# A change to a kernel

A Trainium2 kernel in Tile. Each change is traced through the code before it is run; then its result is given, and at the end why.

## The inputs

From the reference program:

~~~python
D_MODEL = 1024
BATCH = 1
SEQ = 256
DEPTH = 1
MEM_LEN = 256
DA_HEADS = 8
DA_DK = D_MODEL // (2 * DA_HEADS)
DA_DV = 2 * DA_DK
Q_BLOCK = 128
RET_HEADS = 4
RET_DV = D_MODEL // RET_HEADS
RET_DK = RET_DV // 2
RET_CHUNK = 128
MEM_HEADS = 4
MEM_DH = D_MODEL // MEM_HEADS
N_BRANCH = 3
BRANCH_W = D_MODEL
N_GROUPS = 4
EXPERTS_PER_GROUP = 4
N_EXPERTS = N_GROUPS * EXPERTS_PER_GROUP
EXPERT_TOPK = 2
D_FF_EXPERT = D_MODEL // 2
DEEPNORM_ALPHA = (2.0 * DEPTH) ** 0.25
DEEPNORM_BETA = (8.0 * DEPTH) ** -0.25
EPS = 1e-5
SPLIT_SIZES = (DA_HEADS * 2 * DA_DK, DA_HEADS * 2 * DA_DK, DA_HEADS * DA_DV,
               RET_HEADS * RET_DK, RET_HEADS * RET_DK, RET_HEADS * RET_DV, RET_HEADS * RET_DV,
               MEM_HEADS * MEM_DH, N_BRANCH * D_MODEL)
SPLIT_POINTS = tuple(int(v) for v in np.cumsum(SPLIT_SIZES)[:-1])
IN_WIDTH = int(sum(SPLIT_SIZES))
VALUE_SLOTS = (2, 5)
kernel_name = 'hybrid_diffattn_retention_memxattn_hmoe_deepnorm'
~~~

The reference program's inputs, by name, type and shape:

~~~text
x: float32 [1, 256, 1024]
mem: float32 [1, 256, 1024]
w_in: float32 [1, 1024, 10240]
b_gate: float32 [1, 3072]
w_mem_kv: float32 [1, 1024, 2048]
da_lambda: float32 [1, 4, 64]
da_norm_g: float32 [1, 128]
ret_gn_g: float32 [1, 1024]
ret_gn_b: float32 [1, 1024]
w_branch: float32 [1, 3, 1024, 1024]
w_o: float32 [1, 1024, 1024]
ln1_g: float32 [1, 1024]
ln1_b: float32 [1, 1024]
w_rg: float32 [1, 1024, 4]
b_rg: float32 [1, 4]
w_re: float32 [1, 1024, 16]
b_re: float32 [1, 16]
w1: float32 [1, 16, 1024, 512]
w3: float32 [1, 16, 1024, 512]
w2: float32 [1, 16, 512, 1024]
ln2_g: float32 [1, 1024]
ln2_b: float32 [1, 1024]
~~~

## The kernel

This version passes the check below. Parts that the changes do not touch are left out, as marked.

~~~python
import math
from contextlib import ExitStack
import concourse.bass as bass
import concourse.tile as tile
from concourse import mybir
from concourse._compat import with_exitstack
from concourse.masks import make_identity
F32 = mybir.dt.float32
F32R = mybir.dt.float32r
BF16 = mybir.dt.bfloat16
I32 = mybir.dt.int32
AF = mybir.ActivationFunctionType
OP = mybir.AluOpType
AX = mybir.AxisListType
PSUM = bass.MemoryType.PSUM
T, D = 256, 1024
KC = D // 128
NT = T // 128
ALPHA = 2.0 ** 0.25
EPS = 1e-5
LAM0 = 0.2
DA_H, RET_H, MEM_H = 8, 4, 4
NE = 16
FF = 512
SLOTS = 64
BIG = 1e30
RAW_BUFS = 7
HL_BUFS = 4
AHEAD = (5,) * 16
RW = (3, 4, 5)
G0 = (4, 6, 5, 7)
LO = 1
GATHER = (10, 13, 17, 21, 25, 28, 32, 34)
BACK = (37, 40, 45, 50)
BACK0 = (48, 50, 52, 56)
PROD = 8
WARM = (8, 8, 28)
FALLBACK = True
class Weights:
    def __init__(self, nc, pools, halves, plain=(), pieces={}):
        self.nc = nc
        self.raw_p, self.hl_p, self.region = pools
        self.halves = halves
        self.plain = set(plain)
        self.pieces = pieces
        self.n = 2 * len(halves)
        self.raw, self.hl, self.where = {}, {}, {}
        self.loaded = 0
        self.ready = 0
        self.copied = 0
        self.reach = self.n
        self.done = 0
        self.lent = set()
    def load(self, where=None, parts=1):
        if self.loaded == len(self.halves) or (where is not None and where not in self.lent):
            return
        i = self.loaded
        parts = self.pieces.get(i, parts)
        if where is None:
            t = self.raw_p.tile([128, 4, 512], F32, name="raw")
        else:
            t = self.region(where, [128, 4, 512], name="lraw")
        for v, src in self.halves[i]:
            d = v(t)
            n = src.shape[1]
            s = max(1, n // parts)
            for k in range(0, n, s):
                self.nc.sync.dma_start(d[:, k:k + s], src[:, k:k + s])
        self.raw[i], self.where[i] = t, where
        self.loaded += 1
    def lend(self, where):
        self.lent.add(where)
        self.load(where)
    def take_back(self, where):
        self.lent.discard(where)
    def free(self, i):
        del self.raw[i]
        self.load(self.where[i])
    def view(self, j):
        return self.raw[j // 2][:, 2 * (j % 2):2 * (j % 2) + 2, :]
    def copy(self, limit):
        while self.copied < min(self.n, self.done + self.reach) and len(self.hl) < limit and self.copied // 2 in self.raw:
            j = self.copied
            self.copied += 1
            if j // 2 in self.plain:
                continue
            hi = self.hl_p.tile([128, 2, 512], F32R, name="hi")
            lo = self.hl_p.tile([128, 2, 512], F32R, name="lo")
            self.nc.scalar.copy(hi, self.view(j))
            self.hl[j] = (hi, lo)
    def rest(self, count, eng=None):
        while self.ready < self.copied and count > 0:
            j = self.ready
            self.ready += 1
            if j // 2 in self.plain:
                continue
            count -= 1
            hi, lo = self.hl[j]
            (eng or self.nc.vector).tensor_sub(lo, self.view(j), hi)
            if j % 2 == 1:
                self.free(j // 2)
    def fill(self, limit):
        self.rest(self.n)
        while True:
            c = self.copied
            self.copy(min(limit, len(self.hl) + 1))
            self.rest(self.n)
            if self.copied == c:
                return
    def parts(self, j):
        return (self.view(j),) if j // 2 in self.plain else self.hl[j]
    def used(self, j):
        self.done = j + 1
        if j // 2 in self.plain:
            if j % 2 == 1:
                self.free(j // 2)
        else:
            del self.hl[j]
def half_views(w):
    v = w.rearrange("(k p) n -> p k n", p=128)
    n = v.shape[1]
    return [[(lambda t: t, v[:, i:i + 4, :])] for i in range(0, n, 4)]
def down_halves(w2):
    v = w2.rearrange("(k p) n -> p k n", p=128)
    return [[(lambda t: t.rearrange("p (k m) n -> p k (m n)", m=2), v[:, i:i + 2, :])] for i in range(0, 4, 2)]
# ... lines 126 to 145 left out
):
    nc = tc.nc
    ctx.enter_context(tc.manual_schedule())
    consts = ctx.enter_context(tc.tile_pool(name="consts", bufs=1))
    reg = ctx.enter_context(tc.tile_pool(name="reg", bufs=1))
    raw_p = ctx.enter_context(tc.tile_pool(name="rawp", bufs=RAW_BUFS))
    hl_p = ctx.enter_context(tc.tile_pool(name="hlp", bufs=HL_BUFS))
    work = ctx.enter_context(tc.tile_pool(name="work", bufs=2))
    tags = {"mp": ("wA", 3), "daz": ("wA", 3), "sig": ("wB", 3), "mpT": ("wB", 3), "daT": ("wC", 2), "dao": ("wC", 2),
            "daa": ("wD", 2)}
    def temp(shape, name, dt=F32):
        tag, bufs = tags[name]
        return work.tile(shape, dt, name=name, tag=tag, bufs=bufs)
    small = ctx.enter_context(tc.tile_pool(name="small", bufs=2))
    psum = ctx.enter_context(tc.tile_pool(name="psum", bufs=4, space=PSUM))
    def region(i, shape, dt=F32, name="r"):
        return reg.tile(shape, dt, name=f"{name}_{i}", tag=f"R{i}")
    def bank(tag, shape, bufs=4):
        t = psum.tile([128, 512], F32, name=tag, tag=tag, bufs=bufs)
        if shape is None:
            return t
        a, b = shape
        return t.rearrange("p (a b) -> p a b", a=a)
# ... lines 169 to 172 left out
    def block(w, c0):
        return half_views(w[:, c0:c0 + 512])
    def add(kind, g, src, c0):
        names.append((kind, g))
        halves.extend(block(src, c0))
# ... lines 178 to 199 left out
    halves += [wo_l[0], wo_r[0], wo_l[1], wo_r[1]]
    ups = [block(w1[0, e], 0) + block(w3[0, e], 0) for e in range(NE)]
    downs = [down_halves(w2[0, e]) for e in range(NE)]
    plain = []
    halves += ups[0]
    for e in range(NE):
        if e + 1 < NE:
            halves += ups[e + 1]
        plain += [len(halves) + h for h in range(2)]
        halves += downs[e]
    W = Weights(nc, (raw_p, hl_p, region), halves, plain, {len(halves) - 1: 2})
    cols_t = consts.tile([128, 24 + 8 + 8 + 1 + 16], F32, name="cols_t")
    mraw = raw_p.tile([128, KC, T], F32, name="raw")
    mv_ = memT.rearrange("(k p) t -> p k t", p=128)
    nc.sync.dma_start(mraw[:, 0:2], mv_[:, 0:2])
    W.load(parts=2)
    for k in range(2, KC, 2):
        nc.sync.dma_start(mraw[:, k:k + 2], mv_[:, k:k + 2])
    W.load(parts=2)
    xraw = raw_p.tile([128, KC, T], F32, name="raw")
    nc.sync.dma_start(xraw, xT.rearrange("(k p) t -> p k t", p=128))
    for _ in range(RAW_BUFS - 4):
        W.load()
    nc.scalar.dma_start(cols_t, cols)
    lam_t = temp([128, 4, 64], "daz")
    nc.scalar.dma_start(lam_t, bass.AP(tensor=da_lambda.tensor, offset=da_lambda.offset, ap=[[0, 128], [1, 256]]))
    br_t = consts.tile([128, 20], F32, name="br_t")
    nc.scalar.dma_start(br_t, bass.AP(tensor=b_r.tensor, offset=b_r.offset, ap=[[0, 128], [1, 20]]))
    def split_to(hi, lo, src, step):
        n = src.shape[1]
        for k in range(0, n, step):
            nc.scalar.copy(hi[:, k:k + step], src[:, k:k + step])
            nc.vector.tensor_sub(lo[:, k:k + step], src[:, k:k + step], hi[:, k:k + step])
    junk = consts.tile([128, 128], F32, name="junk")
    nc.gpsimd.memset(junk, 1.0)
    nc.scalar.activation(junk[:, 0:1], junk[:, 0:1], AF.Exp)
    mh = region(2, [128, KC, T], F32R, "mh")
    ml = region(3, [128, KC, T], F32R, "ml")
    split_to(mh[:, 0:2], ml[:, 0:2], mraw[:, 0:2], 2)
    W.fill(1)
    split_to(mh[:, 2:4], ml[:, 2:4], mraw[:, 2:4], 2)
    W.fill(2)
    split_to(mh[:, 4:8], ml[:, 4:8], mraw[:, 4:8], 2)
    W.fill(4)
    xh = region(0, [128, KC, T], F32R, "xh")
    xl = region(1, [128, KC, T], F32R, "xl")
    split_to(xh, xl, xraw, 2)
    del mraw, xraw
    W.load()
    W.load()
    W.fill(HL_BUFS)
    ident = consts.tile([128, 128], F32, name="ident")
    make_identity(nc, ident)
    fold = consts.tile([128, SLOTS], F32, name="fold")
    nc.vector.tensor_add(fold, ident[:, 0:SLOTS], ident[:, SLOTS:128])
    ident_r = consts.tile([128, 128], F32R, name="ident_r")
    nc.vector.tensor_copy(ident_r, ident)
    dist = reg.tile([128, 384], F32, name="dist", tag="dist")
    nc.gpsimd.iota(dist[:, 0:256], pattern=[[-1, 256]], base=128, channel_multiplier=1, allow_small_or_imprecise_dtypes=True)
    nc.gpsimd.affine_select(out=dist[:, 0:256], in_=dist[:, 0:256], pattern=[[-1, 256]], compare_op=OP.is_ge,
                            fill=BIG, base=128, channel_multiplier=1)
    nc.gpsimd.tensor_copy(dist[:, 256:384], dist[:, 128:256])
    rel = temp([128, 256], "daa")
    nc.gpsimd.iota(rel, pattern=[[1, 256]], base=0, channel_multiplier=-1, allow_small_or_imprecise_dtypes=True)
    nc.gpsimd.affine_select(out=rel, in_=rel, pattern=[[1, 256]], compare_op=OP.is_ge, fill=1e5, base=0,
                            channel_multiplier=-1)
    decay = reg.tile([128, RET_H, 256], F32, name="decay", tag="sel")
    for h in range(RET_H):
        nc.scalar.activation(decay[:, h, :], rel, AF.Exp, scale=math.log(1.0 - 2.0 ** (-5.0 - h)))
    before = consts.tile([128, 128], BF16, name="before")
    nc.gpsimd.memset(before, 1.0)
    nc.gpsimd.affine_select(out=before, in_=before, pattern=[[1, 128]], compare_op=OP.is_gt, fill=0.0, base=0,
                            channel_multiplier=-1)
    ones = consts.tile([128, 128], BF16, name="ones")
    nc.gpsimd.memset(ones, 1.0)
    lower = consts.tile([128, 4, 4], F32, name="lower")
    nc.gpsimd.memset(lower, 1.0)
    nc.gpsimd.affine_select(out=lower, in_=lower, pattern=[[1, 4], [-1, 4]], compare_op=OP.is_gt, fill=0.0, base=0,
                            channel_multiplier=0)
    mhalf = consts.tile([128, 2], F32, name="mhalf")
    nc.gpsimd.memset(mhalf, -0.5)
    slot1 = consts.tile([128, SLOTS], F32, name="slot1")
    nc.gpsimd.iota(slot1, pattern=[[1, SLOTS]], base=1, channel_multiplier=0, allow_small_or_imprecise_dtypes=True)
    lprod = temp([128, 2, 64], "daT")
    nc.vector.tensor_mul(lprod, lam_t[:, 0:4:2, :], lam_t[:, 1:4:2, :])
    lsum = small.tile([128, 2], F32, name="lsum", bufs=1)
    nc.vector.reduce_sum(lsum, lprod, axis=AX.X)
    lexp = small.tile([128, 2], F32, name="lexp", bufs=1)
    nc.scalar.activation(lexp, lsum, AF.Exp)
    neglam = consts.tile([128, 1], F32, name="neglam")
    nc.vector.tensor_sub(neglam, lexp[:, 1:2], lexp[:, 0:1])
    nc.vector.tensor_scalar(neglam, neglam, -LAM0, None, op0=OP.add)
    mm = {}
    def stationary(j, first, hi, lo, ah, al, k0):
        if first:
            mm[j // 4] = [bank("mm", (2, 256)) for _ in range(2)]
        for kk in range(2):
            k = k0 + kk
            for c in range(4):
                p = mm[j // 4][c // 2][:, c % 2, :]
                cs = slice(c * 128, c * 128 + 128)
                for i, (w, a) in enumerate(((hi, ah), (hi, al), (lo, ah))):
                    nc.tensor.matmul(p, w[:, kk, cs], a[:, k, :], start=(k == 0 and i == 0 and c % 2 == 0),
                                     stop=(k == KC - 1 and i == 2), skip_group_check=True)
    def moving(j, first, hi, lo, ah, al, k0):
        if first:
            mm[j // 4] = [bank("mm", None) for _ in range(2)]
        for kk in range(2):
            k = k0 + kk
            for t in range(NT):
                p = mm[j // 4][t]
                ts = slice(t * 128, t * 128 + 128)
                for i, (w, a) in enumerate(((hi, ah), (lo, ah), (hi, al))):
                    nc.tensor.matmul(p, a[:, k, ts], w[:, kk, :], start=(k == 0 and i == 0),
                                     stop=(k == KC - 1 and i == 2))
    R = {}
    R["mk"] = region(4, [128, KC, T], name="mk")
    R["mq"] = region(6, [128, KC, T], name="mq")
    R["mv"] = region(5, [128, NT, D], name="mv")
    def copy_out(dst, src, scale, eng):
        if eng == 0:
            nc.scalar.activation(dst, src, AF.Copy, scale=scale)
        elif scale == 1.0:
            nc.vector.tensor_copy(dst, src)
        else:
            nc.vector.tensor_scalar(dst, src, scale, None, op0=OP.mult)
    def evac_T(key, g, banks, scale):
        for i, p in enumerate(banks):
            c = 4 * g + 2 * i
            copy_out(R[key][:, c:c + 2, :], p, scale, i)
    def evac_rows(key, g, banks):
        for t, p in enumerate(banks):
            copy_out(R[key][:, t, 512 * g:512 * g + 512], p, 1.0, t)
    def evac(kind, g, banks):
# ... lines 334 to 358 left out
        elif kind[0] == "b":
            n = int(kind[1])
            for i, p in enumerate(banks):
                c = slice(4 * g + 2 * i, 4 * g + 2 * i + 2)
                if n == 2:
                    nc.vector.tensor_mul(R["merged"][:, c, :], R["gate"][:, c, :], p)
                else:
                    s = temp([128, 2, 256], "sig")
                    nc.vector.tensor_mul(s, R["gate"][:, c, :], p)
                    nc.vector.tensor_add(R["merged"][:, c, :], R["merged"][:, c, :], s)
                if n == 1:
                    nc.scalar.copy(R["oh"][:, c, :], R["merged"][:, c, :])
                    nc.vector.tensor_sub(R["ol"][:, c, :], R["merged"][:, c, :], R["oh"][:, c, :])
    side = {}
    def at(slot, f, *a):
        side.setdefault(slot, []).append((f, a))
    def rsqrt_eps(dst, src, scale=1.0):
        nc.vector.tensor_scalar(dst, src, scale, EPS, op0=OP.mult, op1=OP.add)
        nc.gpsimd.tensor_tensor(dst, dst, mhalf[:, 0:dst.shape[1]], op=OP.pow)
    M = {}
    def mem_scores(h, t):
        if t == 0:
            M[h, "s"] = bank("sd", (2, 256))
        for i in range(2):
            nc.tensor.matmul(M[h, "s"][:, t, :], R["mq"][:, 2 * h + i, t * 128:t * 128 + 128],
                             R["mk"][:, 2 * h + i, :], start=(i == 0), stop=(i == 1))
    def mem_max(h):
        s = M[h, "s"]
        st = M[h, "st"] = small.tile([128, 4, 2], F32, name="mst")
        nc.vector.reduce_max(st[:, 0, :], s, axis=AX.X)
        nc.vector.tensor_scalar(st[:, 1, :], st[:, 0, :], -1.0, None, op0=OP.mult)
    def mem_exp(h):
        s, st = M.pop((h, "s")), M[h, "st"]
        p = M[h, "p"] = temp([128, 2, 256], "mp")
        for t in range(NT):
            nc.scalar.activation(p[:, t, :], s[:, t, :], AF.Exp, bias=st[:, 1, t:t + 1], accum_out=st[:, 2, t:t + 1])
    def mem_norm(h):
        p, st = M[h, "p"], M.pop((h, "st"))
        nc.vector.reciprocal(st[:, 3, :], st[:, 2, :])
        for t in range(NT):
            nc.vector.tensor_scalar(p[:, t, :], p[:, t, :], st[:, 3, t:t + 1], None, op0=OP.mult)
    def mem_transpose(h):
        p = M.pop((h, "p"))
        b = bank("sd", (2, 256))
        for m in range(2):
            for t in range(NT):
                nc.tensor.transpose(b[:, m, t * 128:t * 128 + 128], p[:, t, m * 128:m * 128 + 128], ident)
        pT = temp([128, 2, 256], "mpT")
        nc.scalar.copy(pT, b)
        M[h, "pT"] = pT
    def mem_av(h, e):
        if e == 0:
            M[h, "y"] = bank("sd", (2, 256))
        for m in range(2):
            c = 256 * h + 128 * e
            nc.tensor.matmul(M[h, "y"][:, e, :], R["mv"][:, m, c:c + 128], M[h, "pT"][:, m, :],
                             start=(m == 0), stop=(m == 1))
        if e == 1:
            y = M.pop((h, "y"))
            if h == 0:
                R["ym"] = region(7, [128, KC, T], name="ym")
            nc.vector.tensor_copy(R["ym"][:, 2 * h:2 * h + 2, :], y)
    A = {}
    slopes = [2.0 ** (-8.0 * (h + 1.0) / DA_H) for h in range(DA_H)]
    def da_scores(h):
        s = [bank("sd", None) for _ in range(2)]
        for c in range(2):
            ps = slice(64 * c, 64 * c + 64)
            nc.tensor.matmul(s[c][:, 0:256], R["dq"][ps, h, 128:256], R["dk"][ps, h, :], start=True, stop=True)
        for c in range(2):
            ps = slice(64 * c, 64 * c + 64)
            nc.tensor.matmul(s[c][:, 256:384], R["dq"][ps, h, 0:128], R["dk"][ps, h, 0:128], start=True, stop=True)
        z = temp([128, 2, 384], "daz")
        for c in range(2):
            nc.vector.scalar_tensor_tensor(z[:, c, :], dist, -slopes[h], s[c][:, 0:384], op0=OP.mult, op1=OP.add)
        A[h, "z"] = z
    def da_max(h):
        z = A[h, "z"]
        st = A[h, "st"] = small.tile([128, 4, 4], F32, name="dst")
        nc.vector.reduce_max(st[:, 0, 0:2], z[:, :, 0:256], axis=AX.X)
        nc.vector.reduce_max(st[:, 0, 2:4], z[:, :, 256:384], axis=AX.X)
        nc.vector.tensor_scalar(st[:, 1, :], st[:, 0, :], -1.0, None, op0=OP.mult)
    def da_exp(h):
        z, st = A[h, "z"], A[h, "st"]
        for i in range(4):
            ks = slice(0, 256) if i < 2 else slice(256, 384)
            nc.scalar.activation(z[:, i % 2, ks], z[:, i % 2, ks], AF.Exp, bias=st[:, 1, i:i + 1],
                                 accum_out=st[:, 2, i:i + 1])
    def da_combine(h):
        z, st = A.pop((h, "z")), A.pop((h, "st"))
        nc.vector.reciprocal(st[:, 3, :], st[:, 2, :])
        nc.vector.tensor_scalar(st[:, 0, 0:4:2], st[:, 3, 1:4:2], neglam, None, op0=OP.mult)
        a = temp([128, 384], "daa")
        for t, ks in ((0, slice(0, 256)), (1, slice(256, 384))):
            nc.vector.tensor_scalar(a[:, ks], z[:, 1, ks], st[:, 0, 2 * t:2 * t + 1], None, op0=OP.mult)
            nc.vector.scalar_tensor_tensor(a[:, ks], z[:, 0, ks], st[:, 3, 2 * t:2 * t + 1], a[:, ks],
                                           op0=OP.mult, op1=OP.add)
        A[h, "a"] = a
    def da_transpose(h):
        a = A.pop((h, "a"))
        b = bank("sd", None)
        for i in range(3):
            nc.tensor.transpose(b[:, i * 128:i * 128 + 128], a[:, i * 128:i * 128 + 128], ident)
        aT = temp([128, 384], "daT")
        nc.scalar.copy(aT, b[:, 0:384])
        A[h, "aT"] = aT
    def da_av(h):
        aT = A.pop((h, "aT"))
        vs = slice(128 * h, 128 * h + 128)
        b = bank("sd", None)
        nc.tensor.matmul(b[:, 0:128], aT[:, 256:384], R["dv"][:, 0, vs], start=True, stop=True)
        for m in range(2):
            nc.tensor.matmul(b[:, 128:256], aT[:, 128 * m:128 * m + 128], R["dv"][:, m, vs], start=(m == 0),
                             stop=(m == 1))
        st = small.tile([128, 2], F32, name="dss")
        for t in range(NT):
            nc.scalar.activation(junk, b[:, 128 * t:128 * t + 128], AF.Square, accum_out=st[:, t:t + 1])
        A[h, "av"], A[h, "ss"] = b, st
    def da_rms(h):
        rs = A[h, "rs"] = small.tile([128, 2], F32, name="drs")
        rsqrt_eps(rs, A.pop((h, "ss")), 1.0 / 128)
    def da_scale(h):
        b, rs = A.pop((h, "av")), A.pop((h, "rs"))
        o = A[h, "o"] = temp([128, 2, 128], "dao")
        for t in range(NT):
            nc.vector.tensor_scalar(o[:, t, :], b[:, 128 * t:128 * t + 128], rs[:, t:t + 1], None, op0=OP.mult)
    def da_out(h):
        o = A.pop((h, "o"))
        b = bank("sd", None)
        for t in range(NT):
            nc.tensor.transpose(b[:, 128 * t:128 * t + 128], o[:, t, :], ident)
        if h == 0:
            R["yd"] = region(6, [128, KC, T], name="yd")
        nc.vector.tensor_scalar(R["yd"][:, h, :], b[:, 0:256], cols_t[:, 40:41], 1.0 - LAM0, op0=OP.mult, op1=OP.mult)
    G = {}
    def ret_scores(h):
        b = bank("sd", None)
        nc.tensor.matmul(b[:, 0:256], R["rk"][:, h, 0:128], R["rq"][:, h, :], start=True, stop=True)
        nc.tensor.matmul(b[:, 256:384], R["rk"][:, h, 128:256], R["rq"][:, h, 128:256], start=True, stop=True)
        s = temp([128, 384], "daa")
        nc.vector.tensor_mul(s[:, 0:256], b[:, 0:256], decay[:, h, :])
        nc.vector.tensor_mul(s[:, 256:384], b[:, 256:384], decay[:, h, 0:128])
        G[h, "s"] = s
    def ret_av(h):
# ... lines 503 to 508 left out
        mv = G[h, "mv"] = small.tile([128, 2, 2], F32, name="bnm")
        rs = G[h, "rs"] = small.tile([128, 2], F32, name="bnr")
        for t in range(NT):
            bs = small.tile([128, 6], F32, name="bns")
# ... lines 513 to 516 left out
    def ret_norm(h):
        b, mv, rs = G.pop((h, "av")), G.pop((h, "mv")), G.pop((h, "rs"))
        o = G[h, "o"] = temp([128, 2, 256], "mp")
        for t in range(NT):
            nc.vector.tensor_scalar(o[:, t, :], b[:, t, :], mv[:, t, 0:1], rs[:, t:t + 1], op0=OP.subtract,
                                    op1=OP.mult)
    def ret_out(h):
        o = G.pop((h, "o"))
        b = bank("sd", (2, 256))
        for e in range(2):
            for t in range(NT):
                nc.tensor.transpose(b[:, e, t * 128:t * 128 + 128], o[:, t, e * 128:e * 128 + 128], ident)
        if h == 0:
            R["yr"] = region(7, [128, KC, T], name="yr")
        for e in range(2):
            c = 2 * h + e
            nc.scalar.activation(R["yr"][:, c, :], b[:, e, :], AF.Identity, scale=cols_t[:, 24 + c:25 + c],
                                 bias=cols_t[:, 32 + c:33 + c])
    def late_loads():
        R["xt"] = region(5, [128, NT, D], name="xt")
        nc.gpsimd.dma_start(R["xt"], x[0].rearrange("(t p) d -> p t d", p=128))
        R["ln1"] = region(4, [128, 2, D], name="ln1")
        nc.gpsimd.dma_start(R["ln1"], bass.AP(tensor=ln.tensor, offset=ln.offset, ap=[[0, 128], [1, 2 * D]]))
        R["wr"] = temp([128, KC, 20], "daa")
        nc.gpsimd.dma_start(R["wr"], w_r.rearrange("(k p) n -> p k n", p=128))
    wsum = consts.tile([128, 2, 20], F32, name="wsum")
    def router_scale():
        wrg = R["wrg"] = reg.tile([128, KC, 2, 20], F32, name="wrg", tag="dist")
        for n in range(2):
            c = 41 + 8 * n
            nc.vector.tensor_mul(wrg[:, :, n, :], R["wr"], cols_t[:, c:c + 8, None].to_broadcast([128, KC, 20]))
    def router_sums():
        b = bank("sd", None)
        nc.gpsimd.memset(junk, 1.0)
        for k in range(KC):
            nc.tensor.matmul(b[:, 0:40], junk, R["wrg"][:, k].rearrange("p a n -> p (a n)"), start=(k == 0),
                             stop=(k == KC - 1))
        nc.vector.tensor_copy(wsum, b[:, 0:40].rearrange("p (a n) -> p a n", a=2))
        nc.vector.tensor_add(wsum[:, 1, :], wsum[:, 1, :], br_t)
    slot = {}
    for gi, (kind, g) in enumerate(names):
        slot[kind, g] = 4 * gi
    def done(kind, g):
        return slot[kind, g] + 4
    for h in range(MEM_H):
        s = done("mv", 0) + 4 * h if h < 2 else done("mv", 1) + 4 * (h - 2)
        at(s, mem_scores, h, 0)
        at(s + 1, mem_scores, h, 1)
# ... lines 565 to 570 left out
    for h in range(DA_H):
        s = done("dv", 0) + 3 * h if h < 4 else done("dv", 1) + 3 * (h - 4)
        for d, f in enumerate((da_scores, da_max, da_exp, da_combine, da_transpose, da_av, da_rms, da_scale, da_out)):
            at(s + d, f, h)
# ... lines 575 to 578 left out
    at(slot["b0", 0], late_loads)
    at(slot["g1", 0], router_scale)
    at(slot["g1", 0] + 2, router_sums)
    def split_y(key, k):
        if k == 0:
            R["fh"] = region(8, [128, KC, T], F32R, name="fh")
            R["fl"] = region(9, [128, KC, T], F32R, name="fl")
        src = R[key]
        nc.scalar.copy(R["fh"][:, k:k + 2, :], src[:, k:k + 2, :])
        nc.vector.tensor_sub(R["fl"][:, k:k + 2, :], src[:, k:k + 2, :], R["fh"][:, k:k + 2, :])
    for key, b in (("ym", "b2"), ("yd", "b0"), ("yr", "b1")):
        for i in range(4):
            at(slot[b, 0] - 7 + i, split_y, key, 2 * i)
    def start_group(kind, g):
# ... lines 593 to 605 left out
        elif kind == "b1":
            R["oh"] = region(0, [128, KC, T], F32R, "oh")
            R["ol"] = region(1, [128, KC, T], F32R, "ol")
    nproj = 4 * len(names)
    for j in range(nproj):
        kind, g = names[j // 4]
        first = j % 4 == 0
        if first:
            start_group(kind, g)
        hi, lo = W.parts(j)
        if kind[0] == "m" and kind != "mq":
            ah, al = mh, ml
        elif kind[0] == "b":
            ah, al = R["fh"], R["fl"]
        else:
            ah, al = xh, xl
        f = moving if kind in ("mv", "dv", "rv") else stationary
        f(j, first, hi, lo, ah, al, 2 * (j % 4))
        W.used(j)
        if j % 4 == 3:
            evac(kind, g, mm.pop(j // 4))
        W.fill(HL_BUFS)
        for fn, a in side.pop(j, []):
            fn(*a)
    assert not side
    xt, ln1, wrg = R["xt"], R["ln1"], R["wrg"]
    z = [[bank("mm", None) for _ in range(2)] for _ in range(NT)]
    x1 = region(6, [128, NT, D], name="x1")
    x1h = region(8, [128, NT, D], F32R, "x1h")
    x1l = region(9, [128, NT, D], F32R, "x1l")
    preT = region(2, [128, KC, T], name="preT")
    L = small.tile([128, NT, 20], F32, name="L", bufs=1)
    def wo_mm(i, t):
        hi, lo = W.parts(nproj + i)
        hf = (i // 2) % 2
        for kk in range(2):
            k = 4 * (i // 4) + 2 * (i % 2) + kk
            ts = slice(t * 128, t * 128 + 128)
            for n, (w, a) in enumerate(((hi, R["oh"]), (lo, R["oh"]), (hi, R["ol"]))):
                nc.tensor.matmul(z[t][hf], a[:, k, ts], w[:, kk, :], start=(k == 0 and n == 0),
                                 stop=(k == KC - 1 and n == 2))
    def ln_stats(src, prep=None):
        st = small.tile([128, 2, 6], F32, name="lnst")
        mv = small.tile([128, 2], F32, name="lnmv")
        rs = small.tile([128, 1], F32, name="lnrs")
        for h in range(2):
            if prep:
                prep(h)
            nc.vector.bn_stats(st[:, h, :], src[h])
        nc.vector.bn_aggr(mv, st)
        rsqrt_eps(rs, mv[:, 1:2])
        return mv, rs
    def halves_of(a):
        return [a[:, 0:512], a[:, 512:1024]]
    def ln1_stats(t):
        v = halves_of(xt[:, t])
        return ln_stats(v, lambda h: nc.vector.scalar_tensor_tensor(v[h], v[h], ALPHA, z[t][h], op0=OP.mult, op1=OP.add))
    lb = [None, None]
    def pre_T(t, h):
        b = bank("sd", (4, 128))
        for i in range(4):
            k = 4 * h + i
            nc.tensor.transpose(b[:, i, :], xt[:, t, k * 128:k * 128 + 128], ident)
        nc.scalar.copy(preT[:, 4 * h:4 * h + 4, t * 128:t * 128 + 128], b)
    def raw_logits(t, h):
        if h == 0:
            lb[t] = bank("sd", None)
        for k in range(4 * h, 4 * h + 4):
            nc.tensor.matmul(lb[t][:, 0:20], preT[:, k, t * 128:t * 128 + 128], wrg[:, k, 0, :], start=(k == 0),
                             stop=(k == KC - 1))
    def logits(t, mv, rs):
        nrs = small.tile([128, 1], F32, name="nrs")
        nc.vector.tensor_scalar(nrs, rs, -1.0, None, op0=OP.mult)
        q = small.tile([128, 20], F32, name="lq")
        nc.vector.scalar_tensor_tensor(q, wsum[:, 0, :], mv[:, 0:1], lb[t][:, 0:20], op0=OP.mult, op1=OP.subtract)
        nc.vector.scalar_tensor_tensor(L[:, t, :], q, nrs, wsum[:, 1, :], op0=OP.mult, op1=OP.add)
    def warm(n):
        wp = bank("sd", None)
        for i in range(n):
            nc.tensor.matmul(wp[:, 0:128], ones, ones, start=True, stop=True)
    nc.scalar.activation(junk[:, 0:1], cols_t[:, 0:1], AF.Exp)
    nc.vector.tensor_scalar(junk, ident, ALPHA, None, op0=OP.mult)
    for i in range(4):
        for t in range(NT):
            wo_mm(i, t)
        W.used(nproj + i)
        W.fill(HL_BUFS)
    for r in (7, 3):
        W.lend(r)
    W.take_back(3)
    for i in range(4, 8):
        wo_mm(i, 0)
    g1, b1 = halves_of(ln1[:, 0]), halves_of(ln1[:, 1])
    s0 = ln1_stats(0)
    d, v = halves_of(x1[:, 0]), halves_of(xt[:, 0])
    for h in range(2):
        nc.vector.scalar_tensor_tensor(d[h], v[h], s0[0][:, 0:1], g1[h], op0=OP.subtract, op1=OP.mult)
    for h in range(2):
        nc.vector.scalar_tensor_tensor(d[h], d[h], s0[1], b1[h], op0=OP.mult, op1=OP.add)
    for i in range(4, 8):
        wo_mm(i, 1)
        W.used(nproj + i)
        if i == 5:
            pre_T(0, 0)
        elif i == 6:
            pre_T(0, 1)
            raw_logits(0, 0)
        if i < 6:
            W.copy(HL_BUFS)
            W.rest(1, nc.gpsimd)
    W.lend(0)
    W.lend(1)
    raw_logits(0, 1)
    def x1_parts(t, h, eng):
        hs = slice(512 * h, 512 * h + 512)
        nc.scalar.copy(x1h[:, t, hs], x1[:, t, hs])
        if eng:
            eng.tensor_sub(x1l[:, t, hs], x1[:, t, hs], x1h[:, t, hs])
    x1_parts(0, 0, None)
    x1_parts(0, 1, nc.gpsimd)
    s1 = ln1_stats(1)
    logits(0, *s0)
    nc.vector.tensor_sub(x1l[:, 0, 0:512], x1[:, 0, 0:512], x1h[:, 0, 0:512])
    acc = [None, None]
    def acc_init(t):
        acc[t] = [bank("mm", None) for _ in range(2)]
        for h in range(2):
            nc.tensor.matmul(acc[t][h], junk, x1[:, t, 512 * h:512 * h + 512], start=True, stop=True)
    pre_T(1, 0)
    warm(WARM[0])
    pre_T(1, 1)
    raw_logits(1, 0)
    raw_logits(1, 1)
    acc_init(0)
    shift1 = small.tile([128, 1], F32, name="shift")
    nc.vector.scalar_tensor_tensor(shift1, s1[0][:, 0:1], -1.0, s1[1], op0=OP.mult, op1=OP.mult)
    d, v = halves_of(x1[:, 1]), halves_of(xt[:, 1])
    W.copy(HL_BUFS)
    nc.scalar.activation(d[0], v[0], AF.Identity, scale=s1[1], bias=shift1)
    logits(1, *s1)
    nc.gpsimd.tensor_mul(d[0], d[0], g1[0])
    nc.gpsimd.tensor_add(d[0], d[0], b1[0])
    W.copy(HL_BUFS)
    x1_parts(1, 0, nc.gpsimd)
    warm(WARM[1])
    def st_tile(shape, name, dt=F32):
        return small.tile(shape, dt, name=name, bufs=1)
    Lg = L.rearrange("p t (g i) -> p (t g) i", i=4)
    vi = Lg[:, :, :, None].to_broadcast([128, 10, 4, 4])
    vj = Lg[:, :, None, :].to_broadcast([128, 10, 4, 4])
    gt = temp([128, 10, 4, 4], "daT")
    eq = temp([128, 10, 4, 4], "daa")
    nc.vector.tensor_tensor(eq, vj, vi, op=OP.is_equal)
    nc.vector.tensor_tensor(gt, vj, vi, op=OP.is_gt)
    nc.vector.tensor_mul(eq, eq, lower[:, None, :, :].to_broadcast([128, 10, 4, 4]))
    nc.vector.tensor_add(gt, gt, eq)
    rank = st_tile([128, NT, 5, 4], "rank")
    nc.vector.reduce_sum(rank.rearrange("p t g i -> p (t g) i"), gt, axis=AX.X)
    goh = st_tile([128, NT, 4], "goh")
    nc.vector.tensor_scalar(goh, rank[:, :, 0, :], 0.0, None, op0=OP.is_equal)
    Am = st_tile([128, NT, 4, 4], "Am", BF16)
    for t in range(NT):
        nc.vector.scalar_tensor_tensor(Am[:, t], rank[:, t, 1:5, :], 2.0, goh[:, t, :, None].to_broadcast([128, 4, 4]),
                                       op0=OP.is_lt, op1=OP.mult)
    Af = Am.rearrange("p t g e -> p t (g e)")
    pb = bank("sd", None)
    nc.tensor.matmul(pb[:, 0:16], before, Af[:, 0, :], start=True, stop=True)
    nc.tensor.matmul(pb[:, 16:32], ones, Af[:, 0, :], start=True, stop=False)
    nc.tensor.matmul(pb[:, 16:32], before, Af[:, 1, :], start=False, stop=True)
    nc.tensor.matmul(pb[:, 32:48], ones, Af[:, 0, :], start=True, stop=False)
    nc.tensor.matmul(pb[:, 32:48], ones, Af[:, 1, :], start=False, stop=True)
    warm(WARM[2])
    place = consts.tile([128, NT, NE], F32, name="place")
    nc.vector.scalar_tensor_tensor(place, pb[:, 0:32].rearrange("p (t e) -> p t e", t=NT), 1.0, Af, op0=OP.add,
                                   op1=OP.mult)
    counts = consts.tile([128, NE + 1], I32, name="counts")
    Cw = consts.tile([128, NT, NE, 2], F32R, name="Cw")
    cnt_f = st_tile([128, NE + 1], "cnt_f")
    nc.vector.tensor_copy(cnt_f[:, 0:NE], pb[:, 32:48])
    Q = {}
    def weights_1():
        gmax = st_tile([128, NT], "gmax")
        nc.vector.reduce_max(gmax, L[:, :, 0:4], axis=AX.X)
        o = temp([128, 2, NT, 4, 4], "dao")
        for t in range(NT):
            for n in range(2):
                nc.vector.scalar_tensor_tensor(o[:, n, t], rank[:, t, 1:5, :], float(n),
                                               goh[:, t, :, None].to_broadcast([128, 4, 4]), op0=OP.is_equal,
                                               op1=OP.mult)
        of = Q["o"] = o.rearrange("p n t g e -> p n t (g e)")
        gex = Q["gex"] = st_tile([128, NT, 4], "gex")
        nc.vector.tensor_sub(gex, L[:, :, 0:4], gmax[:, :, None].to_broadcast([128, NT, 4]))
        nc.scalar.activation(gex, gex, AF.Exp)
        ev = Q["ev"] = temp([128, 2, NT, 16], "dao")
        for n in range(2):
            nc.vector.tensor_mul(ev[:, n], of[:, n], L[:, :, 4:20])
        top = st_tile([128, 2, NT], "top")
        nc.vector.reduce_sum(top, ev, axis=AX.X)
        e2 = Q["e2"] = st_tile([128, NT], "e2")
        nc.vector.tensor_sub(e2, top[:, 1], top[:, 0])
        nc.scalar.activation(e2, e2, AF.Exp)
    def weights_2():
        nc.vector.reduce_max(cnt_f[:, NE:], cnt_f[:, 0:NE], axis=AX.X)
        gsum = st_tile([128, NT], "gsum")
        nc.vector.reduce_sum(gsum, Q["gex"], axis=AX.X)
        nc.vector.tensor_copy(counts, cnt_f)
        den = st_tile([128, NT], "den")
        nc.vector.scalar_tensor_tensor(den, Q["e2"], 1.0, gsum, op0=OP.add, op1=OP.mult)
        cc = Q["cc"] = st_tile([128, 2, NT], "cc")
        nc.vector.reciprocal(cc[:, 0], den)
        nc.vector.tensor_mul(cc[:, 1], cc[:, 0], Q["e2"])
    def weights_3():
        of, ev, cc = Q["o"], Q["ev"], Q["cc"]
        for n in range(2):
            nc.vector.tensor_mul(ev[:, n], of[:, n], cc[:, n, :, None].to_broadcast([128, NT, 16]))
        nc.vector.tensor_add(ev[:, 0], ev[:, 0], ev[:, 1])
        nc.vector.tensor_copy(Cw[:, :, :, 0], ev[:, 0])
        nc.vector.tensor_sub(Cw[:, :, :, 1], ev[:, 0], Cw[:, :, :, 0])
    B = {}
    def batch_select(key, entries):
        s = reg.tile([128, NT, 4, 2, SLOTS], F32R, name="sel", tag="sel")
        if entries[0][0] != entries[1][0]:
            e0 = entries[0][0]
            for t in range(NT):
                nc.vector.tensor_tensor(s[:, t, :, 0, :], slot1[:, None, :].to_broadcast([128, 4, SLOTS]),
                                        place[:, t, e0:e0 + 4, None].to_broadcast([128, 4, SLOTS]), op=OP.is_equal)
        else:
            for i, (e, base) in enumerate(entries):
                q = small.tile([128, NT], F32, name="plc")
                nc.vector.tensor_scalar(q, place[:, :, e], -float(base), None, op0=OP.add)
                nc.vector.tensor_tensor(s[:, :, i, 0, :], slot1[:, None, :].to_broadcast([128, NT, SLOTS]),
                                        q[:, :, None].to_broadcast([128, NT, SLOTS]), op=OP.is_equal)
        B[key, "S"] = s
    pair_regions = (2, 4, 3)
    def batch_gather(key, i):
        if (key, "xg", 0) not in B:
            for n in range(2):
                r = pair_regions[(2 * key + n) % 3]
                B[key, "xg", n] = region(r, [128, KC, 2, 2, SLOTS], F32R, "xg")
        k0, part = 2 * (i // 2), i % 2
        src = x1l if part else x1h
        s = B[key, "S"]
        b = bank("sd", (2, 256))
        for kk in range(2):
            k = k0 + kk
            for t in range(NT):
                nc.tensor.matmul(b[:, kk, :], src[:, t, k * 128:k * 128 + 128], s[:, t, :, 0, :], start=(t == 0),
                                 stop=(t == 1))
        v = b.rearrange("p k (e s) -> p k e s", e=4)
        for n in range(2):
            dst = B[key, "xg", n][:, k0:k0 + 2, :, part, :]
            if key == 0 and n == 1 and i in G0:
                nc.vector.tensor_copy(dst, v[:, :, 2 * n:2 * n + 2, :])
            else:
                nc.scalar.copy(dst, v[:, :, 2 * n:2 * n + 2, :])
    c_ring = st_tile([128, 8], "cring")
    def batch_dup(key):
        for t in range(NT):
            nc.gpsimd.tensor_copy(B[key, "S"][:, t, :, 1, :], B[key, "S"][:, t, :, 0, :])
    def batch_back(key, i, e):
        s = B[key, "S"].rearrange("p t e a s -> p t e (a s)")
        b = bank("sd", None)
        for t in range(NT):
            nc.tensor.matmul(b[:, t * 128:t * 128 + 128], s[:, t, i, :], ident_r, start=True, stop=True)
        for t in range(NT):
            nc.tensor.matmul(b[:, 256:258], s[:, t, i, :], Cw[:, t, e, :], start=(t == 0), stop=(t == 1))
        B[key, "ST", i] = E["st"][:, 4 * (key % 2) + i, :]
        nc.scalar.copy(B[key, "ST", i], b[:, 0:256])
        n = 4 * (key % 2) + i
        B[key, "c", i] = c_ring[:, n:n + 1]
        nc.vector.reduce_sum(B[key, "c", i], b[:, 256:258], axis=AX.X)
    y_ring = region(5, [128, 2, 2, 512], F32R, "y")
    E = {"ny": 0}
    def up(wq, j0, key, i, name, extra=None):
        p = bank("sd", None)
        for q in range(4):
            ws = wq.parts(j0 + q)
            for kk in range(2):
                k = 2 * q + kk
                a = B[key, "xg", i // 2][:, k, i % 2].rearrange("p a s -> p (a s)")
                for n, w in enumerate(ws):
                    nc.tensor.matmul(p, a, w[:, kk, :], start=(k == 0 and n == 0), stop=(k == KC - 1 and n == 1))
            wq.used(j0 + q)
            if q == 3:
                r = temp([128, 512], name)
                nc.scalar.copy(r, p)
            if extra:
                extra(q)
            wq.fill(HL_BUFS)
        return r
    def fold_T(p, r, n):
        for f in range(4):
            nc.tensor.matmul(p[:, f, 64 * n:64 * n + 64], r[:, f * 128:f * 128 + 128], fold, start=True, stop=True)
    def hidden(p):
        sh = temp([128, 4, SLOTS], "dao")
        hm = temp([128, 4, SLOTS], "daa")
        def product():
            nc.scalar.activation(sh, p[:, :, 0:SLOTS], AF.Silu)
            nc.vector.tensor_mul(hm, sh, p[:, :, SLOTS:128])
        return hm, product
    def down(wq, j0, hm, c, extra=None):
# ... lines 907 to 909 left out
        for k in range(4):
# ... lines 911 to 915 left out
            if k == 3:
                nc.scalar.activation(y[:, 0], p, AF.Copy, scale=c)
                nc.vector.scalar_tensor_tensor(y[:, 1], p, c, y[:, 0], op0=OP.mult, op1=OP.subtract)
            if extra:
                extra(k)
            wq.fill(HL_BUFS)
        return y
    def scatter(y, st):
        for t in range(NT):
            for n in range(2):
                for m in range(2):
                    rs = slice(64 * m, 64 * m + 64)
                    nc.tensor.matmul(acc[t][m], st[rs, t * 128:t * 128 + 128], y[rs, n, :], start=False, stop=True,
                                     skip_group_check=True)
    late = {}
    def when(e, s, f, *a):
        late.setdefault(12 * e + s, []).append((f, a))
    def pieces(e, s0):
        def f(q):
            for fn, a in late.pop(12 * e + s0 + q, []):
                fn(*a)
        return f
    for b in range(4):
        first = 4 * b - 4
        if b:
            when(first, 9, batch_select, b, [(4 * b + i, 0) for i in range(4)])
            for i, n in enumerate(GATHER):
                when(first, n, batch_gather, b, i)
            when(first, 30, batch_dup, b)
        for i in range(4):
            when(first, (BACK if b else BACK0)[i], batch_back, b, i, 4 * b + i)
    batch_select(0, [(i, 0) for i in range(4)])
    nc.vector.scalar_tensor_tensor(d[1], v[1], s1[0][:, 0:1], g1[1], op0=OP.subtract, op1=OP.mult)
    nc.vector.scalar_tensor_tensor(d[1], d[1], s1[1], b1[1], op0=OP.mult, op1=OP.add)
    x1_parts(1, 1, nc.vector)
    for i in (0, 2, 1, 3):
        batch_gather(0, i)
    W.rest(LO)
    for i in (4, 6, 5, 7):
        batch_gather(0, i)
    batch_dup(0)
    W.fill(HL_BUFS)
    for s, f in zip(RW, (weights_1, weights_2, weights_3)):
        when(-1, s, f)
    j = nproj + 8
    def last_init():
        acc_init(1)
        E["st"] = region(6, [128, 8, T], F32R, "st")
    def up_both(wq, j0, key, i, early, extra=(None, None)):
        r = up(wq, j0, key, i, "mp", extra[0])
        p = bank("sd", (4, 128))
        for f, a in early:
            f(*a)
        fold_T(p, r, 0)
        r = up(wq, j0 + 4, key, i, "mpT", extra[1])
        fold_T(p, r, 1)
        return p
    hid, product = hidden(up_both(W, j, 0, 0, [(last_init, ())], (pieces(-1, 0), pieces(-1, 4))))
    j += 8
    product()
    prev = None
    for e in range(NE):
        W.reach = AHEAD[e]
        nxt = None
        if e + 1 < NE:
            n = (e + 1) // 4, (e + 1) % 4
            pT = up_both(W, j, *n, [(scatter, prev)] if prev else [], (pieces(e, 0), pieces(e, 4)))
            j += 8
            nxt, product = hidden(pT)
            when(e, PROD, product)
        if e == 13:
            ln2 = region(2, [128, 2, D], name="ln2")
            nc.gpsimd.dma_start(ln2, bass.AP(tensor=ln.tensor, offset=ln.offset + 2 * D, ap=[[0, 128], [1, 2 * D]]))
        y = down(W, j, hid, B[e // 4, "c", e % 4], pieces(e, 8))
        j += 4
        if e + 1 == NE:
            scatter(*prev)
        prev = (y, B[e // 4, "ST", e % 4])
        hid = nxt
    scatter(*prev)
    assert j == W.n and not late
    if FALLBACK:
        most = nc.values_load(counts[0:1, NE:NE + 1], min_val=0, max_val=T)
        with tc.If(most > SLOTS, preferred_fallthrough_block=False):
            for e in range(NE):
                cnt = nc.values_load(counts[0:1, e:e + 1], min_val=0, max_val=T)
                with tc.If(cnt > SLOTS, preferred_fallthrough_block=False):
# ... lines 1003 to 1009 left out
                    for i in range(1, 4):
                        wq = Weights(nc, (raw_p, hl_p, region), ups[e] + downs[e], (4, 5))
                        for _ in range(RAW_BUFS):
                            wq.load()
                        wq.fill(HL_BUFS)
                        hid, product = hidden(up_both(wq, 0, key, i, ()))
                        product()
# ... lines 1017 to 1020 left out
    shift = small.tile([128, 1], F32, name="shift")
    nc.vector.scalar_tensor_tensor(shift, s0[0][:, 0:1], -1.0, s0[1], op0=OP.mult, op1=OP.mult)
    s1 = ln_stats(acc[1])
    def half(h):
        return slice(512 * h, 512 * h + 512)
    for h in range(2):
        nc.scalar.activation(acc[0][h], acc[0][h], AF.Identity, scale=s0[1], bias=shift)
        nc.vector.tensor_mul(f[:, 0, half(h)], acc[0][h], ln2[:, 0, half(h)])
        nc.gpsimd.tensor_add(f[:, 0, half(h)], f[:, 0, half(h)], ln2[:, 1, half(h)])
        nc.sync.dma_start(out[0, 0:128, half(h)], f[:, 0, half(h)])
    for h in range(2):
        nc.vector.scalar_tensor_tensor(acc[1][h], acc[1][h], s1[0][:, 0:1], ln2[:, 0, half(h)], op0=OP.subtract,
                                       op1=OP.mult)
        nc.vector.scalar_tensor_tensor(f[:, 1, half(h)], acc[1][h], s1[1], ln2[:, 1, half(h)], op0=OP.mult, op1=OP.add)
        nc.scalar.dma_start(out[0, 128:256, half(h)], f[:, 1, half(h)])
def kernel(**inputs):
# ... lines 1037 to 1052 left out
    for name, a in feeds.items():
        a = np.ascontiguousarray(a)
        arrays[f"in_{name}_dram"] = a
        args.append(nc.dram_tensor(f"in_{name}_dram", a.shape, mybir.dt.from_np(a.dtype), kind="ExternalInput").ap())
    args.append(nc.dram_tensor("out_0_dram", (1, T, D), F32, kind="ExternalOutput").ap())
# ... lines 1058 to 1062 left out
~~~

## The check

Each version is built for the chip and then run in the instruction-level simulator with its race detector on. The run must end, and the outputs must be finite and agree with the reference within bounds. A version can fail by a data race, a semaphore race, a deadlock, NaN or inf, wrong values, a read of memory that it has not written, or a refusal by the build. The simulator fills memory that was never written with NaN and refuses most reads of bytes that still belong to an earlier tile. Tile gives a tile its slot at its first write; tiles of one tag take their slots in the order in which the code first writes them, while other ready work may be reordered; a deadlock over slots is found when the kernel is built. The race detector takes semaphore waits and drains, with what follows from them, as order. Queue order serves between TensorE's matmuls and transposes, except in the row-tile case below; on another engine it does not order a compute instruction's write after an earlier compute instruction's read, whatever the distance. It also counts as data races, when nothing orders them, two engines on one PSUM bank and 32-partition quadrant, reads included; two matmuls from different row tiles of one tiling mode into one bank and quadrant; and two Pool instructions in which different Q7 cores both read or both write the same 16 partitions, the cores being counted from each operand's start partition. A wait on an engine's compute instruction covers its earlier compute instructions. Most reads of SBUF or PSUM bytes last written under another tensor's name are refused, padding included.

## Change 1, to the kernel above

~~~diff
--- before.py
+++ after.py
@@ -24,12 +24,13 @@
 FF = 512
 SLOTS = 64
 BIG = 1e30
-RAW_BUFS = 7
+RAW_BUFS = 8
 HL_BUFS = 4
 AHEAD = (5,) * 16
 RW = (3, 4, 5)
 G0 = (4, 6, 5, 7)
 LO = 1
+POOL = (0, 1, 4, 6)
 GATHER = (10, 13, 17, 21, 25, 28, 32, 34)
 BACK = (37, 40, 45, 50)
 BACK0 = (48, 50, 52, 56)
@@ -43,6 +44,7 @@
         self.halves = halves
         self.plain = set(plain)
         self.pieces = pieces
+        self.pool = ()
         self.n = 2 * len(halves)
         self.raw, self.hl, self.where = {}, {}, {}
         self.loaded = 0
@@ -88,7 +90,7 @@
             lo = self.hl_p.tile([128, 2, 512], F32R, name="lo")
             self.nc.scalar.copy(hi, self.view(j))
             self.hl[j] = (hi, lo)
-    def rest(self, count, eng=None):
+    def rest(self, count):
         while self.ready < self.copied and count > 0:
             j = self.ready
             self.ready += 1
@@ -96,7 +98,8 @@
                 continue
             count -= 1
             hi, lo = self.hl[j]
-            (eng or self.nc.vector).tensor_sub(lo, self.view(j), hi)
+            eng = self.nc.gpsimd if j in self.pool else self.nc.vector
+            eng.tensor_sub(lo, self.view(j), hi)
             if j % 2 == 1:
                 self.free(j // 2)
     def fill(self, limit):
@@ -252,8 +255,6 @@
     make_identity(nc, ident)
     fold = consts.tile([128, SLOTS], F32, name="fold")
     nc.vector.tensor_add(fold, ident[:, 0:SLOTS], ident[:, SLOTS:128])
-    ident_r = consts.tile([128, 128], F32R, name="ident_r")
-    nc.vector.tensor_copy(ident_r, ident)
     dist = reg.tile([128, 384], F32, name="dist", tag="dist")
     nc.gpsimd.iota(dist[:, 0:256], pattern=[[-1, 256]], base=128, channel_multiplier=1, allow_small_or_imprecise_dtypes=True)
     nc.gpsimd.affine_select(out=dist[:, 0:256], in_=dist[:, 0:256], pattern=[[-1, 256]], compare_op=OP.is_ge,
@@ -629,6 +630,7 @@
             fn(*a)
     assert not side
     xt, ln1, wrg = R["xt"], R["ln1"], R["wrg"]
+    W.pool = [nproj + 8 + i for i in POOL]
     z = [[bank("mm", None) for _ in range(2)] for _ in range(NT)]
     x1 = region(6, [128, NT, D], name="x1")
     x1h = region(8, [128, NT, D], F32R, "x1h")
@@ -690,7 +692,7 @@
             wo_mm(i, t)
         W.used(nproj + i)
         W.fill(HL_BUFS)
-    for r in (7, 3):
+    for r in (3, 7):
         W.lend(r)
     W.take_back(3)
     for i in range(4, 8):
@@ -712,7 +714,7 @@
             raw_logits(0, 0)
         if i < 6:
             W.copy(HL_BUFS)
-            W.rest(1, nc.gpsimd)
+            W.rest(1)
     W.lend(0)
     W.lend(1)
     raw_logits(0, 1)
@@ -723,6 +725,7 @@
             eng.tensor_sub(x1l[:, t, hs], x1[:, t, hs], x1h[:, t, hs])
     x1_parts(0, 0, None)
     x1_parts(0, 1, nc.gpsimd)
+    W.copy(3)
     s1 = ln1_stats(1)
     logits(0, *s0)
     nc.vector.tensor_sub(x1l[:, 0, 0:512], x1[:, 0, 0:512], x1h[:, 0, 0:512])
@@ -740,8 +743,8 @@
     shift1 = small.tile([128, 1], F32, name="shift")
     nc.vector.scalar_tensor_tensor(shift1, s1[0][:, 0:1], -1.0, s1[1], op0=OP.mult, op1=OP.mult)
     d, v = halves_of(x1[:, 1]), halves_of(xt[:, 1])
-    W.copy(HL_BUFS)
     nc.scalar.activation(d[0], v[0], AF.Identity, scale=s1[1], bias=shift1)
+    nc.vector.scalar_tensor_tensor(d[1], v[1], s1[0][:, 0:1], g1[1], op0=OP.subtract, op1=OP.mult)
     logits(1, *s1)
     nc.gpsimd.tensor_mul(d[0], d[0], g1[0])
     nc.gpsimd.tensor_add(d[0], d[0], b1[0])
@@ -779,7 +782,6 @@
     nc.vector.scalar_tensor_tensor(place, pb[:, 0:32].rearrange("p (t e) -> p t e", t=NT), 1.0, Af, op0=OP.add,
                                    op1=OP.mult)
     counts = consts.tile([128, NE + 1], I32, name="counts")
-    Cw = consts.tile([128, NT, NE, 2], F32R, name="Cw")
     cnt_f = st_tile([128, NE + 1], "cnt_f")
     nc.vector.tensor_copy(cnt_f[:, 0:NE], pb[:, 32:48])
     Q = {}
@@ -819,6 +821,7 @@
         for n in range(2):
             nc.vector.tensor_mul(ev[:, n], of[:, n], cc[:, n, :, None].to_broadcast([128, NT, 16]))
         nc.vector.tensor_add(ev[:, 0], ev[:, 0], ev[:, 1])
+        Cw = Q["Cw"] = late_t[:, 128:192].rearrange("p (t e n) -> p t e n", t=NT, e=NE)
         nc.vector.tensor_copy(Cw[:, :, :, 0], ev[:, 0])
         nc.vector.tensor_sub(Cw[:, :, :, 1], ev[:, 0], Cw[:, :, :, 0])
     B = {}
@@ -868,7 +871,7 @@
         for t in range(NT):
             nc.tensor.matmul(b[:, t * 128:t * 128 + 128], s[:, t, i, :], ident_r, start=True, stop=True)
         for t in range(NT):
-            nc.tensor.matmul(b[:, 256:258], s[:, t, i, :], Cw[:, t, e, :], start=(t == 0), stop=(t == 1))
+            nc.tensor.matmul(b[:, 256:258], s[:, t, i, :], Q["Cw"][:, t, e, :], start=(t == 0), stop=(t == 1))
         B[key, "ST", i] = E["st"][:, 4 * (key % 2) + i, :]
         nc.scalar.copy(B[key, "ST", i], b[:, 0:256])
         n = 4 * (key % 2) + i
@@ -945,7 +948,6 @@
         for i in range(4):
             when(first, (BACK if b else BACK0)[i], batch_back, b, i, 4 * b + i)
     batch_select(0, [(i, 0) for i in range(4)])
-    nc.vector.scalar_tensor_tensor(d[1], v[1], s1[0][:, 0:1], g1[1], op0=OP.subtract, op1=OP.mult)
     nc.vector.scalar_tensor_tensor(d[1], d[1], s1[1], b1[1], op0=OP.mult, op1=OP.add)
     x1_parts(1, 1, nc.vector)
     for i in (0, 2, 1, 3):
@@ -953,6 +955,9 @@
     W.rest(LO)
     for i in (4, 6, 5, 7):
         batch_gather(0, i)
+    late_t = reg.tile([128, 192], F32R, name="late", tag="dist")
+    ident_r = late_t[:, 0:128]
+    nc.gpsimd.tensor_copy(ident_r, ident)
     batch_dup(0)
     W.fill(HL_BUFS)
     for s, f in zip(RW, (weights_1, weights_2, weights_3)):
~~~

### Trace

1. The hunks, in order.
   - `RAW_BUFS = 8`: the `raw` tag gains one 8 KiB slot.
   - `POOL`, `self.pool`, `rest(count)`: the engine for `lo` now depends on `j in self.pool`.
   - `ident_r` leaves `consts`.
   - `W.pool` is set after the projections.
   - `lend` order becomes 3, 7.
   - `W.rest(1)` loses its engine argument.
   - A `W.copy(3)` is added before `ln1_stats(1)`; one `W.copy(HL_BUFS)` goes.
   - The first `d[1]` instruction moves earlier.
   - `Cw` leaves `consts` and becomes `late_t[:, 128:192]`, via `Q["Cw"]`.
   - `late_t`, tag `dist`, is created before `batch_dup(0)`; `ident_r` is its first 128 columns.

2. Does the eighth buffer fit? Bytes per partition, rounded to 32:
   - `reg`: ten regions of 8192 = 81920, `dist` 1536, `sel` 4096: 87552.
   - `rawp`: 8 × 8192 = 65536.
   - `hlp`: `hi` and `lo`, 4 × 4096 each: 32768.
   - `work`: wA 3 × 3072, wB 3 × 2048, wC 2 × 1536, wD 2 × 1536: 21504.
   - `consts` without the two removed tiles: 256 + 96 + 512 + 512 + 256 + 256 + 256 + 64 + 32 + 256 + 32 + 160 + 128 + 96 = 2912.
   - `small`: the printed tiles come to 2048.
   
   The sum is 212320. The Trainium skill's SBUF page leaves about 208 KiB after the descriptor scratch, about 212,800, so about 500 bytes remain. With `ident_r` (512) and `Cw` (256) still in `consts` it would be 213088, over by about 250. `late_t` is 768 bytes in a 1536-byte slot and adds nothing. Left-out lines could hold small tiles; the printed ones fit.

3. Start-up with eight slots. `mraw`, halves 0 and 1, `xraw`, then `range(RAW_BUFS - 4)` gives four more: eight tiles. `fill(2)` rests quarter 1 and `free(0)` loads another half, whose slot comes from half 0, all of whose reads were already written. After `del mraw, xraw` two loads follow. In steady state eight halves are held, `loaded = 8 + freed`. No load needs a slot whose last reader comes later in the code.

4. Which halves do the lent regions receive? Let B be the first `wo` half. After the last projection `fill(HL_BUFS)`, quarters `nproj`..`nproj+3` are ready, B and B+1 freed, so `loaded` = B+10. The loop `for i in range(4)` frees B+2 and B+3: B+12. Then `lend(3)` takes B+12 and `lend(7)` takes B+13. With seven buffers and order 7, 3, region 7 took B+11 and region 3 took B+12. So the swap keeps the same half in region 3.

5. Is region 3 given up in time? `ups[0]` is B+4..B+7, `ups[1]` B+8..B+11, `downs[0]` B+12, B+13. Key 1 asks for region `pair_regions[2]` = 3 at `when(0, 10, ...)`, which is `pieces(0, 8)` with k = 2. Half B+12 serves k = 0 and 1 of the first `down`. The body of `down` is partly left out, but two quarters of that half precede k = 2. After `take_back(3)`, `free` calls `load(3)` and returns, since 3 is not in `lent`. Nothing reloads region 3, so the gather can take it.

6. The new engine choice. `W.pool` holds `nproj+8`, `+9`, `+12`, `+14`. At i = 4, `copy` makes quarter +8 and `rest(1)` subtracts on Pool; i = 5 does the same for +9 and `free(B+4)` loads B+14. These match the engine used previously. Quarters +12 and +14 come from `W.fill` inside the first `up`. Operands are SBUF raw, `hi` and `lo`, all from partition 0, so each Q7 core keeps its own 16 partitions; no PSUM operand appears. The `hi` input comes from ScalarE and the raw slot is released only after both subtractions, which are tracked accesses. All callers of `rest` pass one argument; the fallback `wq` has `pool = ()`.

7. Can `W.copy(3)` stall? After i = 7 `hl` holds +8 and +9. `copy(3)` makes +10 in the slot of +6, whose matmuls are issued and whose `used` ran. The surviving later `W.copy(HL_BUFS)` makes +11 in the slot of +7. `W.rest(LO)` subtracts +10 on VectorE; the next `fill` does +11 and frees B+5. No `lo` is consumed before `up` reads `parts(nproj+10)`. Every needed slot has its readers earlier in the code.

8. The moved `d[1]` line. It needs `v[1]`, `s1` and `g1[1]`; `ln1_stats(1)` produced the first two earlier and `late_loads` the third. `d, v` for t = 1 are assigned just above. It writes `x1[:, 1, 512:1024]`, which nobody reads until the second `d[1]` line. That line still reads `b1[1]` in region 4 ahead of `batch_gather(0, ...)`, which takes region 4. The value is unchanged.

9. Does `late_t` disturb the one `dist` slot? Order of owners: `dist` (last read in `da_scores`), `wrg` (last read in `raw_logits(1, 1)`), then `late_t`, first written by `nc.gpsimd.tensor_copy(ident_r, ident)`. `raw_logits(1, 1)` precedes it, so Pool waits on a release from TensorE, whose work does not wait on Pool's later instructions. No cycle forms.

10. Who writes each byte of `late_t` before its reads? Columns 0..127: that copy, SBUF to SBUF, F32 to F32R, exact for 0 and 1. Columns 128..191: 2 × 16 × 2 = 64 elements; the rearrange with t = 2, e = 16 leaves n = 2, and `weights_3` writes both n at `when(-1, 5)`. The first `batch_back` is at 12·(-4) + 48 = 0, after -12 + 5 = -7. Thus both parts are written under the name `late` before the matmuls read them. `late_t` is assigned before either closure runs. Lines 1003 to 1009 are left out; whether they name `Cw` cannot be read.

11. Weighing: no fault stands. The tightest point is space, about 500 bytes in step 2; the riskiest new access is Pool's write of `ident_r` into the slot of `wrg`, closed by `raw_logits(1, 1)` standing earlier and the tag's release wait. The changed version is expected to pass.

Verdict before the run: it passes the check (chance of passing: 85 in 100).

### Result

The version passed the check.

## Why change 1 passed

A near version deadlocked:

~~~text
DeadlockException: Deadlock detected!
Tile late_4240 (needed by I-4241, InstTensorCopy from kernel.py::692) is waiting for a slot of tag 'dist' of pool 'reg' (bufs=1); all of that tag's slots are held by wrg_3731.
Tile raw_4274 (needed by I-4275, InstDMACopy from kernel.py::70) is waiting for a slot of tag 'raw' (without tag= or offset=, a tile's tag is its name) of pool 'rawp' (bufs=8); all of that tag's slots are held by raw_3762, raw_3843, raw_3907, raw_3969, raw_4031, raw_4099, raw_4159, raw_4227.
[cut]
~~~

From that version to this one:

~~~diff
--- before.py
+++ after.py
@@ -688,7 +688,4 @@
     nc.scalar.activation(junk[:, 0:1], cols_t[:, 0:1], AF.Exp)
     nc.vector.tensor_scalar(junk, ident, ALPHA, None, op0=OP.mult)
-    late_t = reg.tile([128, 192], F32R, name="late", tag="dist")
-    ident_r = late_t[:, 0:128]
-    nc.vector.tensor_copy(ident_r, ident)
     for i in range(4):
         for t in range(NT):
@@ -696,5 +693,5 @@
         W.used(nproj + i)
         W.fill(HL_BUFS)
-    for r in (7, 3):
+    for r in (3, 7):
         W.lend(r)
     W.take_back(3)
@@ -786,5 +783,4 @@
                                    op1=OP.mult)
     counts = consts.tile([128, NE + 1], I32, name="counts")
-    Cw = late_t[:, 128:192].rearrange("p (t e n) -> p t e n", t=NT, e=NE)
     cnt_f = st_tile([128, NE + 1], "cnt_f")
     nc.vector.tensor_copy(cnt_f[:, 0:NE], pb[:, 32:48])
@@ -826,4 +822,5 @@
             nc.vector.tensor_mul(ev[:, n], of[:, n], cc[:, n, :, None].to_broadcast([128, NT, 16]))
         nc.vector.tensor_add(ev[:, 0], ev[:, 0], ev[:, 1])
+        Cw = Q["Cw"] = late_t[:, 128:192].rearrange("p (t e n) -> p t e n", t=NT, e=NE)
         nc.vector.tensor_copy(Cw[:, :, :, 0], ev[:, 0])
         nc.vector.tensor_sub(Cw[:, :, :, 1], ev[:, 0], Cw[:, :, :, 0])
@@ -875,5 +872,5 @@
             nc.tensor.matmul(b[:, t * 128:t * 128 + 128], s[:, t, i, :], ident_r, start=True, stop=True)
         for t in range(NT):
-            nc.tensor.matmul(b[:, 256:258], s[:, t, i, :], Cw[:, t, e, :], start=(t == 0), stop=(t == 1))
+            nc.tensor.matmul(b[:, 256:258], s[:, t, i, :], Q["Cw"][:, t, e, :], start=(t == 0), stop=(t == 1))
         B[key, "ST", i] = E["st"][:, 4 * (key % 2) + i, :]
         nc.scalar.copy(B[key, "ST", i], b[:, 0:256])
@@ -959,4 +956,7 @@
     for i in (4, 6, 5, 7):
         batch_gather(0, i)
+    late_t = reg.tile([128, 192], F32R, name="late", tag="dist")
+    ident_r = late_t[:, 0:128]
+    nc.gpsimd.tensor_copy(ident_r, ident)
     batch_dup(0)
     W.fill(HL_BUFS)
~~~

The place most likely to break was tag `dist`, which has one slot. Rule from the code and message: a tile of that tag gets the slot at its first write, and every reader of the previous owner must be able to finish without anything queued behind that write.

The near version first wrote `late` with `nc.vector.tensor_copy(ident_r, ident)` before the `wo_mm` loop. The slot was held by `wrg_3731`, whose remaining readers are the matmuls in `raw_logits`. These read `preT`, transposed from `xt`, which `ln1_stats` writes on VectorE, behind I-4241. So the copy waited for work that waited for the copy. The `raw_4274` line is likely the knock-on: the `raw` slot waited for here comes free only after `tensor_sub` on `lo`, VectorE work also queued behind it; the message does not name that pair.

In the passing version the first write stands after `batch_gather(0, i)`, hence after `raw_logits(1, 1)`, and is `nc.gpsimd.tensor_copy(ident_r, ident)`. The last reader of `wrg` needs nothing from behind it. `ident_r` and `Cw` are still written before `batch_back` first reads them. The same diff also changes the lend order from 7, 3 to 3, 7; no run of the passing version with the order 7, 3 is shown, so what that hunk does alone is left open.

On a chip. No chip run of this version is shown, and a pass in the simulator leaves that open.

The trace in hindsight. The forecast was right. Step 9 decided it: the owners of `dist` in order, with `raw_logits(1, 1)` before the write of `late_t`.

Step 2 is false: "`small`: the printed tiles come to 2048". They come to 1984 (1152 in double-buffered tags, 832 in single ones). The total is then 212256, about 550 bytes remain, and keeping both tiles in `consts` would exceed the limit by about 200.

Step 7's "No `lo` is consumed before `up` reads `parts(nproj+10)`" holds only for the `lo` of +10 and +11: the first `up` starts at `parts(nproj+8)` and reads the `lo` of +8 and +9 before that. Its conclusion stands.

Step 5 rested partly on the left-out body of `down`, and step 10 left open whether the hidden fallback lines name `Cw`. The pass settles that the pools fit the build and that region 3 is released in time in this order.

To carry over. When a tile moves into a one-slot tag, check that its first write comes after the last reader of the previous owner, and that this reader depends on nothing queued behind that write on the writing engine.
